# A change to a kernel

A Trainium2 kernel in raw Bass. Each change is traced through the code before it is run; then its result is given, and at the end why.

## The inputs

From the reference program:

~~~python
D_MODEL = 1024
BATCH = 1
SEQ = 256
DEPTH = 2
GRID_W = 64
NA_HEADS = 8
NA_HEAD_DIM = 64
NA_WIDTH = NA_HEADS * NA_HEAD_DIM
NA_KR_MAX = 8
NA_KW = 16
HY_WIDTH = 512
HY_SHORT = 3
HY_POS_BANDS = 16
HY_POS_DIM = 1 + 2 * HY_POS_BANDS
HY_FFN_HIDDEN = 64
HY_DECAY_TARGET = 1e-2
HY_FAST_PCT = 0.3
HY_SLOW_PCT = 1.5
HY_FILTER_SCALE = 0.03
N_BRANCHES = 2
IN_WIDTH = 3 * NA_WIDTH + 3 * HY_WIDTH + N_BRANCHES * D_MODEL
PEER_HEADS = 8
PEER_NKEYS = 128
PEER_N = PEER_NKEYS * PEER_NKEYS
PEER_DKEY = 256
PEER_TOPK = 16
PEER_CHUNK = 128
EPS = 1e-6
kernel_name = "hybrid_na_hyena_peer_encoder"
_drawn_inputs = setup_inputs
def setup_inputs(seed: int = 0) -> dict:
    key = jax.random.key(seed)
    ks = iter(jax.random.split(key, 32))
    def nrm(shape, scale):
        return jax.random.normal(next(ks), shape, jnp.float32) * scale
    return {
        "x": nrm((BATCH, SEQ, D_MODEL), 1.0),
        "norm1_g": 1.0 + nrm((DEPTH, D_MODEL), 0.02),
        "w_in": nrm((DEPTH, D_MODEL, IN_WIDTH), D_MODEL ** -0.5),
        "gate_b": nrm((DEPTH, N_BRANCHES, D_MODEL), 0.02),
        "na_q_g": 1.0 + nrm((DEPTH, NA_HEAD_DIM), 0.02),
        "na_k_g": 1.0 + nrm((DEPTH, NA_HEAD_DIM), 0.02),
        "na_rpb": nrm((DEPTH, NA_HEADS, 2 * NA_KR_MAX - 1, 2 * NA_KW - 1), 0.02),
        "hy_conv_w": nrm((DEPTH, HY_SHORT, 3 * HY_WIDTH), HY_SHORT ** -0.5),
        "hy_conv_b": nrm((DEPTH, 3 * HY_WIDTH), 0.02),
        "hy_w1": nrm((DEPTH, HY_POS_DIM, HY_FFN_HIDDEN), HY_POS_DIM ** -0.5),
        "hy_b1": nrm((DEPTH, HY_FFN_HIDDEN), 0.02),
        "hy_freq": 1.0 + nrm((DEPTH, HY_FFN_HIDDEN), 0.02),
        "hy_w2": nrm((DEPTH, HY_FFN_HIDDEN, HY_FFN_HIDDEN), HY_FFN_HIDDEN ** -0.5),
        "hy_b2": nrm((DEPTH, HY_FFN_HIDDEN), 0.02),
        "hy_w3": nrm((DEPTH, HY_FFN_HIDDEN, 2 * HY_WIDTH), HY_FILTER_SCALE * HY_FFN_HIDDEN ** -0.5),
        "hy_bias": nrm((DEPTH, HY_WIDTH), 1.0),
        "w_up_na": nrm((DEPTH, NA_WIDTH, D_MODEL), NA_WIDTH ** -0.5),
        "w_up_hy": nrm((DEPTH, HY_WIDTH, D_MODEL), HY_WIDTH ** -0.5),
        "w_out": nrm((DEPTH, D_MODEL, D_MODEL), D_MODEL ** -0.5),
        "norm2_g": 1.0 + nrm((DEPTH, D_MODEL), 0.02),
        "peer_wq": nrm((DEPTH, D_MODEL, PEER_HEADS * PEER_DKEY), D_MODEL ** -0.5),
        "peer_subkeys": nrm((DEPTH, PEER_HEADS, 2, PEER_NKEYS, PEER_DKEY // 2), (PEER_DKEY // 2) ** -0.5),
        "peer_u": nrm((DEPTH, PEER_N, D_MODEL), D_MODEL ** -0.5),
        "peer_v": nrm((DEPTH, PEER_N, D_MODEL), D_MODEL ** -0.5),
    }
def setup_inputs(seed=0):
    import zlib
    import numpy as np
    out = dict(_drawn_inputs(seed))
    spreads = {}
    factors = {'gate_b': 8.0,
     'na_q_g': 8.0,
     'na_k_g': 8.0,
     'na_rpb': 8.0,
     'hy_b1': 8.0,
     'hy_freq': 8.0,
     'hy_b2': 8.0,
     'norm2_g': 8.0,
     'peer_wq': 2.918,
     'peer_subkeys': 2.918,
     'peer_u': 3.248,
     'peer_v': 2.905}
    for name, (base, spread) in spreads.items():
        noise = np.random.default_rng([zlib.crc32(name.encode()), seed]).standard_normal(out[name].shape)
        drawn = base * np.exp(spread * noise) if base else spread * noise
        out[name] = __import__('jax').numpy.asarray(drawn.astype(out[name].dtype))
    for name, factor in factors.items():
        out[name] = (out[name] * factor).astype(out[name].dtype)
    return out
~~~

## The kernel

This version passes the check below. Parts that the changes do not touch are left out, as marked.

~~~python
import math
from contextlib import ExitStack
import numpy as np
import concourse.bass as bass
from concourse import mybir
from concourse.alu_op_type import AluOpType as ALU
P = 128
D = 1024
S = 256
DEPTH = 2
GRID_W = 64
ROWS = S // GRID_W
NH = 8
HD = 64
KR_MAX = 8
KW = 16
HW = 512
BANDS = 16
POS = 1 + 2 * BANDS
FFN = 64
PH = 8
NK = 128
TOPK = 16
EPS = 1e-6
KT = D // P
TT = S // P
RING = 4
HT = D // 2
T_QK, T_V, T_HY, T_GATE = 0, 8, 12, 24
T_UP, T_OUT, T_WQ, T_U = 40, 48, 56, 72
T_VT = T_U + NK
TILES = T_VT + NK
GROUPS = TILES // RING
AHEAD = 2
SORTED = 52
ROUTED = 60
FULL, SHORT = 3, 4
CANDS = FULL * TOPK + (TOPK - FULL) * SHORT
ONES = 8
LOW_AT = 80
PACE = 233
TOK = 4
# ... lines 43 to 50 stand in the diff
WARM = 20
F32 = mybir.dt.float32
BF16 = mybir.dt.bfloat16
F32R = mybir.dt.float32r
U32 = mybir.dt.uint32
ACT = mybir.ActivationFunctionType
AX = mybir.AxisListType.X
POOL_TILES = T_VT
LOWEST = -3.0e38
MAGIC = 1.5 * 2.0 ** 23
TWO_PI_HI = 6.28125
TWO_PI_LO = 2.0 * math.pi - TWO_PI_HI
PI_BELOW = 3.1415925
class Signal:
    def __init__(self, sem, per_layer):
        self.sem, self.per_layer = sem, per_layer
    def at(self, layer, count):
        return layer * self.per_layer + count
def encoder_kernel(nc, x_in, stream, subkeys, cols, ffn_cols, w1_in, w2_in, w3_in, skip_in, rpb_in,
                   pos_in, dft_in, decay_in, spread_in, mask_in, mats_in, iota_in, out):
    ctx = ExitStack()
    with ctx:
        def sb(name, shape, dt=F32):
            return ctx.enter_context(nc.sbuf_tensor(name, shape, dt))
        def sem(name):
            return ctx.enter_context(nc.semaphore(name))
        def sig(name, per_layer):
            return Signal(sem(name), per_layer)
        arena_at = (nc.sbuf_base + 31) // 32 * 32
        arena = sb("arena", [P, NK * S])
        ring = sb("ring", [P, RING, D])
        xT = sb("xT", [P, KT, S])
        act_parts = sb("act_parts", [P, 2, KT, S], F32R)
        act_hi, act_lo = act_parts[:, 0, :, :], act_parts[:, 1, :, :]
        w_hi = sb("w_hi", [P, 2 * AHEAD, HT], F32R)
        w_lo = sb("w_lo", [P, 2 * AHEAD, HT], F32R)
        e_hi = sb("e_hi", [P, AHEAD, S], F32R)
        e_lo = sb("e_lo", [P, AHEAD, S], F32R)
        mats = sb("mats", [P, 3, P])
        iota = sb("iota", [P, P])
        iota_k = sb("iota_k", [P, TOPK])
        eps_col = sb("eps_col", [P, 1])
        iota_t = sb("iota_t", [P, NK, 2], BF16)
        cols_sb = sb("cols_sb", [P, DEPTH, N_COLS])
        half_gate_b = sb("half_gate_b", [P, DEPTH, 16])
        v_rms = sb("v_rms", [P, 3, TT])
        norm_tmp = sb("norm_tmp", [P, 3, S])
        soft = sb("soft", [P, 2, 3, TT])
        slotT = sb("slotT", [P, 5, S], BF16)
        table_dummy = sb("table_dummy", [P, 1])
        token_col = sb("token_col", [P, 1])
        place_u = sb("place_u", [P, PH * TOPK], U32)
        weight_u = sb("weight_u", [P, PH * TOPK])
        weights_out = nc.dram_tensor("weights_out", (NK * NK * S, 1), F32, kind="Internal").ap()
# ... lines 105 to 108 left out
        bank = [ctx.enter_context(nc.psum_tensor(f"bank{i}", [P, 512], F32)) for i in range(8)]
# ... lines 110 to 143 left out
        h1, h2, arg, turns = part(61, P), part(62, P), part(63, P), part(64, P)
# ... lines 145 to 170 left out
        pick = part(112, PH * TOPK, TOPK)
        top_s = part(120, 2 * PH, TOPK)
        top_i = part(121, 2 * PH, TOPK, dt=U32)
        top_if = part(122, PH, 2, TOPK)
        place_f = part(123, PH * TOPK)
        best_i = part(123.5, PH, TOPK, dt=U32)
        rank = part(124, 2, PH * TOPK, dt=U32)
        rank_f = part(125, 2, PH * TOPK)
        best_all = part(126, TT, PH * TOPK)
        expd = part(127, TT, PH * TOPK)
# ... lines 181 to 185 left out
        iota_ps = bank[4][:, NK:NK + TOPK]
        index_ps = bank[4][:, S:2 * S].rearrange("p (h s k) -> p h s k", s=2, k=TOPK)
        second_ps = bank[5][:, 0:PH * TOPK].rearrange("p (h k) -> p h k", k=TOPK)
# ... lines 189 to 212 left out
        lo_ready = [sig(f"lo_ready{half}", TILES) for half in range(2)]
# ... lines 214 to 285 left out
        places_made = sem("places_made")
        spread_out = sem("spread_out")
# ... lines 288 to 306 left out
        def _(sp):
            def load(n, slot):
                sp.dma_start(ring[:, slot, :], stream[bass.ds(n, 1), :, :].rearrange("a p n -> (a p) n")
                             ).then_inc(ring_full[slot].sem, 16)
            def refill(turn, slot):
                for half in range(2):
                    sp.wait_ge(lo_ready[half].sem, turn * RING + (slot + 1 - RING))
                load(turn * RING + slot, slot)
            def layer_loads(l):
# ... lines 316 to 328 left out
                def taps(slot):
                    if slot == 0:
                        small(taps_in, spread, spread_in)
                    elif slot == 1:
                        small(taps_in, w3, w3_in[at].rearrange("a p b n -> (a p) b n"))
                    elif slot == 3:
                        small(taps_in, skip[0:1, :], skip_in[at, :])
                        small(taps_in, decay[:, :, :], decay_in)
                for slot in range(RING):
                    refill(l * GROUPS + 1, slot)
                    taps(slot)
                for r in range(ROWS):
                    for slot in (2 * (r % 2), 2 * (r % 2) + 1):
                        refill(l * GROUPS + 2 + r // 2, slot)
                        if slot % 2 == 0:
                            offsets(r)
                small(tables_in, mask, mask_in)
                for slot in range(RING):
                    refill(l * GROUPS + 4, slot)
                    if slot % 2 == 0:
                        two = slice(slot, slot + 2)
                        small(tables_in, dft[:, two, :, :], dft_in[:, two, :, :])
                with sp.Fori(l * GROUPS + 5, (l + 1) * GROUPS) as turn:
                    for slot in range(RING):
                        refill(turn, slot)
            def load_x(b):
                two = slice(2 * b, 2 * b + 2)
                sp.dma_start(xT[:, two, :], x_in[:, two, :]).then_inc(x_loaded[b], 16)
            def load_half(tile, half):
                columns = slice(half * HT, (half + 1) * HT)
                sp.dma_start(ring[:, tile, columns], stream[tile:tile + 1, :, columns].rearrange("a p n -> (a p) n")
                             ).then_inc((head_loaded[tile], ring_full[tile].sem)[half], 16)
            load_half(0, 0)
            load_x(0)
            load_half(1, 0)
            load_x(1)
            load_x(2)
            load_half(0, 1)
            load_x(3)
            load_half(1, 1)
            sp.dma_start(iota[:, :], iota_in).then_inc(iota_in_sbuf, 16)
            sp.dma_start(mats[:, :, :], mats_in).then_inc(mats_loaded, 16)
            load(2, 2)
            load(3, 3)
            for l in range(DEPTH):
                layer_loads(l)
                if l + 1 < DEPTH:
                    for slot in range(RING):
                        refill((l + 1) * GROUPS, slot)
            for b in range(KT // 2):
                two = slice(2 * b, 2 * b + 2)
                sp.wait_ge(x_summed.sem, x_summed.at(DEPTH - 1, b + 1))
                sp.dma_start(out[:, two, :], xT[:, two, :]).then_inc(stored, 16)
            sp.wait_ge(stored, 16 * (KT // 2))
        def low_parts(eng, l, i, tile, halves=(0, 1)):
            for half in halves:
                eng.wait_ge(hi_ready.sem, hi_ready.at(l, i * (2 * RING) + (2 * tile + half + 1)))
                part_ = 2 * (tile % AHEAD) + half
                eng.tensor_tensor(w_lo[:, part_, :], ring[:, tile % RING, half * HT:(half + 1) * HT],
                                  w_hi[:, part_, :].bitcast(F32), ALU.subtract).then_inc(lo_ready[half].sem, 1)
        @block.gpsimd
        def _(pool):
            def low_half(l, tile, half, nr):
                pool.wait_ge(hi_ready.sem, hi_ready.at(l, nr))
                part_ = 2 * (tile % AHEAD) + half
                pool.tensor_tensor(w_lo[:, part_, :], ring[:, tile % RING, half * HT:(half + 1) * HT],
                                   w_hi[:, part_, :].bitcast(F32), ALU.subtract).then_inc(lo_ready[half].sem, 1)
            def pool_layer(l):
                if l:
                    pool.wait_ge(layer_chain, l)
                for half in range(2):
                    for tile in range(AHEAD):
# ... lines 401 to 419 stand in the diff
                        "p a t -> p (a t)"), e_hi[:, n % AHEAD, :].bitcast(F32), ALU.subtract
                        ).then_inc(e_lo_ready.sem, 1)
                expert_low(0, 0)
# ... lines 423 to 439 stand in the diff
            def high_wait(l, i, tile):
                slot = ring_full[tile % RING]
                act.wait_ge(slot.sem, slot.at(l, i * 16 + 16 * (tile // RING + 1)))
                if tile >= AHEAD:
                    act.wait_ge(tile_done.sem, tile_done.at(l, i * RING + (tile + 1 - AHEAD)))
            def high_half(tile, half):
                nc.scalar.activation(w_hi[:, 2 * (tile % AHEAD) + half, :],
                                     ring[:, tile % RING, half * HT:(half + 1) * HT], ACT.Copy
                                     ).then_inc(hi_ready.sem, 1)
            def high_parts(l, i, tile):
                high_wait(l, i, tile)
                for half in range(2):
                    high_half(tile, half)
            act.dma_start(cols_sb[:, :, :], cols).then_inc(cols_in, 16)
            def act_layer(l):
                n_split = [0]
                col = cols_sb[:, l, :]
                def split_next():
                    n = n_split[0]
                    n_split[0] += 1
                    high_parts(l, 0, n)
                def link(ins):
                    steps[0] += 1
                    ins.then_inc(act_chain, 1)
                    act.wait_ge(act_chain, steps[0])
                def root(tmp, src, n, done):
                    nc.scalar.activation(tmp[0:n, 0, :], src, ACT.Sqrt, bias=eps_col[0:n, :]).then_inc(done, 1)
                def load_table(function):
                    nc.scalar.activation(table_dummy[:, :], eps_col[:, :], function)
                def tile_wait(tile):
                    assert n_split[0] == tile + AHEAD
                    split_next()
                def copy_tile(tile, m, dst):
                    tile_wait(tile)
                    nc.scalar.activation(dst, bank[m % 4][:, 0:S], ACT.Copy).then_inc(tile_copied.sem, 1)
                def raw_high(n, k, src):
                    gain = (C_G1, C_G2)[n - 1]
                    nc.scalar.activation(raw_hi[n][:, k, :], src, ACT.Copy,
                                         scale=col[:, gain + k:gain + k + 1]).then_inc(raw_hi_ready.sem, 1)
                def x_pair(b):
                    if l:
                        return delta[b][:, :]
                    return xT[:, 2 * b:2 * b + 2, :].rearrange("p a t -> p (a t)")
                def raw_high_pair(b):
                    if l:
                        act.wait_ge(x_summed.sem, x_summed.at(l - 1, b + 1))
                    else:
                        act.wait_ge(x_loaded[b], 16)
# ... lines 488 to 512 left out
                def first_half(tile):
                    slot = ring_full[tile]
                    if l:
                        act.wait_ge(slot.sem, slot.at(l, 16))
# ... lines 517 to 523 left out
                def second_half(tile):
                    if not l:
                        slot = ring_full[tile]
                        act.wait_ge(slot.sem, slot.at(l, 16))
# ... lines 528 to 530 left out
                def next_halves(tile, between):
                    slot = ring_full[tile]
                    act.wait_ge(slot.sem, slot.at(l, 16))
# ... lines 534 to 683 left out
                def query_low(w, s, first=False):
                    act.wait_ge(tile_done.sem, tile_done.at(l, w * RING + (T_WQ + s + 1)))
                    if not first:
# ... lines 687 to 701 left out
                with act.Fori(2, (T_U - T_WQ) // RING) as w:
# ... lines 703 to 710 left out
                def first_low(i, n):
                    act.wait_ge(tile_done.sem, tile_done.at(l, i * RING + (T_U + n + 1)))
                    nc.scalar.activation(first_lo[:, n % RING, :], bank[n % 4][:, S:2 * S], ACT.Copy
                                         ).then_inc(first_lo_ready.sem, 1)
                def gelu(i, n):
                    act.wait_ge(first_sum.sem, first_sum.at(l, i * RING + (n + 1)))
                    nc.scalar.activation(experts[:, bass.ds(i * RING + n, 1), :].rearrange("p a t -> p (a t)"),
                                         bank[n % 4][:, 0:S], ACT.Gelu_apprx_tanh).then_inc(gelu_done.sem, 1)
                def gelus(first, count):
                    with act.Fori(0, count // RING) as i:
                        for s in range(RING):
                            first_low(i, first + s)
                            high_parts(l, i, T_U + first + s + AHEAD)
                            gelu(i, first + s - 2)
                def expert_high(i, n):
                    nc.scalar.activation(e_hi[:, n % AHEAD, :], experts[:, bass.ds(i * RING + n, 1), :].rearrange(
                        "p a t -> p (a t)"), ACT.Copy).then_inc(e_hi_ready.sem, 1)
                def late_gelu(i, n, to=fresh):
                    act.wait_ge(tile_done.sem, tile_done.at(l, i * RING + (T_U + ROUTED + n + 1)))
                    nc.scalar.activation(u_lo[:, n % 2, :], bank[n % 2][:, S:2 * S], ACT.Copy
                                         ).then_inc(u_lo_ready.sem, 1)
                    high_parts(l, i, T_U + ROUTED + n + AHEAD)
# ... lines 733 to 738 left out
                for n in range(RING):
                    first_low(0, n)
                    high_parts(l, 0, T_U + n + AHEAD)
# ... lines 742 to 744 left out
                for n in range(SORTED - 2 * RING, SORTED):
                    first_low(0, n)
                    high_parts(l, 0, T_U + n + AHEAD)
# ... lines 748 to 761 left out
                with act.Fori(0, TGROUPS // RING) as i:
# ... lines 763 to 770 left out
                def v_parts(i, n):
                    act.wait_ge(tile_done.sem, tile_done.at(l, i * RING + (T_VT + n + 1)))
                    expert_high(i, n + AHEAD)
                    high_parts(l, i, T_VT + n + AHEAD)
# ... lines 775 to 778 left out
                with act.Fori(0, NK // RING - 2) as i:
# ... lines 780 to 803 left out
        def _(dve):
# ... lines 805 to 808 left out
            def dve_layer(l):
# ... lines 810 to 814 left out
                def refine(tmp, src, t, y, n):
                    y0 = tmp[0:n, 1, :]
                    link(V.reciprocal(y0, tmp[0:n, 0, :]))
                    link(V.scalar_tensor_tensor(t, src, EPS, y0, ALU.add, ALU.mult))
                    link(V.scalar_tensor_tensor(t, t, -0.5, y0, ALU.mult, ALU.mult))
                    return V.scalar_tensor_tensor(y, t, 1.5, y0, ALU.add, ALU.mult)
# ... lines 821 to 825 left out
                def add_squares(nr, total, squares):
# ... lines 827 to 829 left out
                    else:
                        dve.wait_ge(sq_used.sem, sq_used.at(l, nr))
                        ins = V.tensor_tensor(total, total, squares, ALU.add)
# ... lines 833 to 873 left out
                def sine_argument(n, b):
                    dve.wait_ge(ffn_done.sem, ffn_done.at(l, n))
                    link(V.tensor_scalar(arg, bank[5][:, 0:P], ffn_col[:, b:b + 1], ffn_col[:, 1:2],
                                         ALU.add, ALU.mult))
                    link(V.tensor_scalar(turns, arg, 1.0 / (2.0 * math.pi), MAGIC, ALU.mult, ALU.add))
                    link(V.tensor_scalar(turns, turns, MAGIC, None, ALU.subtract))
                    link(V.scalar_tensor_tensor(arg, turns, -TWO_PI_HI, arg, ALU.mult, ALU.add))
                    link(V.scalar_tensor_tensor(arg, turns, -TWO_PI_LO, arg, ALU.mult, ALU.add))
# ... lines 882 to 888 left out
                def add_delta(b, dst):
                    dve.wait_ge(delta_done.sem, delta_done.at(l - 1, b + 1))
                    V.tensor_tensor(dst, delta[b][:, :], x_pair(b), ALU.add).then_inc(x_summed.sem, 1)
# ... lines 892 to 921 left out
                V.tensor_tensor(norm_tmp[:, 1, :], norm_tmp[:, 0, :], norm_tmp[:, 1, :], ALU.add
# ... lines 923 to 927 left out
                link(V.scalar_tensor_tensor(v_tmp_ps, v_ms_ps, EPS, v_rms[:, 1, :], ALU.add, ALU.mult))
                link(V.scalar_tensor_tensor(v_tmp_ps, v_tmp_ps, -0.5, v_rms[:, 1, :], ALU.mult, ALU.mult))
                V.scalar_tensor_tensor(v_rms[:, 2, :], v_tmp_ps, 1.5, v_rms[:, 1, :], ALU.add, ALU.mult
# ... lines 931 to 939 left out
                if l == 0:
                    dve.wait_ge(iota_in_sbuf, 16)
                    V.tensor_copy(iota_k[:, :], iota[:, 0:TOPK])
# ... lines 943 to 958 left out
                V.tensor_tensor(w3_sd[:, 0, :], w3[:, 0, :], w3[:, 1, :], ALU.add)
# ... lines 960 to 963 left out
                for n in range(4):
# ... lines 965 to 967 left out
                    if n == 0:
                        link(ins)
                        ins = V.tensor_tensor(filters[0:1, 0, 0, :], filters[0:1, 0, 0, :],
                                              skip[0:1, :], ALU.add)
# ... lines 972 to 975 left out
                for h in range(NH):
                    ins = V.tensor_tensor(bias[:, h, :, :], bias[:, h, :, :],
                                          mask_ps.unsqueeze(1).to_broadcast([P, TT, S]), ALU.add)
                ins.then_inc(bias_ready.sem, 1)
                dve.wait_ge(bias_ready.sem, bias_ready.at(l, 1))
                for ri in range(2):
# ... lines 982 to 984 left out
                    V.tensor_tensor(spectrum[:, ri, 0, :], even, odd, ALU.add)
                    first, second = (odd, even) if ri else (even, odd)
                    V.tensor_tensor(spectrum[:, ri, 1, :], first, second, ALU.subtract).then_inc(spec_ready.sem, 1)
                def conv(n):
                    dve.wait_ge(tile_copied.sem, tile_copied.at(l, 8 + n + 1))
                    w = C_CW + 3 * n
                    link(V.tensor_scalar(u[:, n, :], u_pad[:, n, 1:S + 1], col[:, w + 1:w + 2],
                                         col[:, C_CB + n:C_CB + n + 1], ALU.mult, ALU.add))
                    link(V.scalar_tensor_tensor(u[:, n, :], u_pad[:, n, 0:S], col[:, w:w + 1], u[:, n, :],
                                                ALU.mult, ALU.add))
                    link(V.scalar_tensor_tensor(u[:, n, :], u_pad[:, n, 2:S + 2], col[:, w + 2:w + 3], u[:, n, :],
                                                ALU.mult, ALU.add))
                def head_scores(h):
                    dve.wait_ge(scores_done.sem, scores_done.at(l, h + 1))
                    link(V.scalar_tensor_tensor(scores[:, h % 2, :, :].rearrange("p a t -> p (a t)"),
                                                bank[4 + h % 2][:, :], HD ** -0.5,
                                                bias[:, h, :, :].rearrange("p a t -> p (a t)"),
                                                ALU.mult, ALU.add))
# ... lines 1003 to 1038 left out
                def mixed_halves(ri):
                    dve.wait_ge(z_even_kept.sem, z_even_kept.at(l, ri + 1))
                    dve.wait_ge(zf_done.sem, zf_done.at(l, 2 * ri + 2))
                    first, second = bank[4 + 2 * ri][:, :], bank[5 + 2 * ri][:, :]
                    link(V.tensor_tensor(first, z_even[:, ri, :], second, ALU.add))
# ... lines 1044 to 1052 left out
                def times_spectrum(f, re_out, im_out):
# ... lines 1054 to 1057 left out
                    link(V.tensor_tensor(im_out, prod[:, f, 1, :], im, ALU.add))
                def fold_spectrum():
                    for ri in range(2):
                        first, second = prod[:, 0, ri, :], bank[5 + 2 * ri][:, :]
                        V.tensor_tensor(spec_y[:, ri, ri, :], first, second, ALU.add)
                        ins = V.tensor_tensor(spec_y[:, ri, 1 - ri, :], first, second, ALU.subtract)
# ... lines 1064 to 1073 left out
                def gated_attention(m):
                    up_product(m)
                    V.scalar_tensor_tensor(merged[:, m, :], gates[:, m, :], 1.0, bank[m % 4][:, 0:S],
                                           ALU.add, ALU.mult).then_inc(up_used.sem, 1)
                def gated_sum(m):
                    up_product(8 + m)
                    top = bank[m % 4][:, S:2 * S]
                    link(V.scalar_tensor_tensor(top, gates[:, 8 + m, :], 1.0, bank[m % 4][:, 0:S],
                                                ALU.add, ALU.mult))
                    V.tensor_tensor(top, top, merged[:, m, :], ALU.add).then_inc(merged_sum.sem, 1)
# ... lines 1084 to 1124 left out
                for m in range(8):
                    dve.wait_ge(tile_done.sem, tile_done.at(l, T_OUT + m + 1))
                    mid = bank[4 + m % 4][:, 0:S]
                    V.scalar_tensor_tensor(mid, mid, 0.5, xT[:, m, :], ALU.mult, ALU.add
# ... lines 1129 to 1134 left out
                def add_query(w, s):
                    dve.wait_ge(q_lo_ready.sem, q_lo_ready.at(l, w * RING + (s + 1)))
                    q_ps = bank[s % 4][:, 0:S]
                    V.tensor_tensor(q_ps, q_ps, q_lo[:, s % 2, :], ALU.add).then_inc(q_sum.sem, 1)
                def scale_queries(w, s):
                    add_query(w, s)
                    dve.wait_ge(q_sum.sem, q_sum.at(l, w * RING + (s + 1)))
                    V.tensor_tensor(q2T[:, bass.ds(w * RING + s, 1), :].rearrange("p a t -> p (a t)"),
# ... lines 1143 to 1147 left out
                with dve.Fori(2, (T_U - T_WQ) // RING) as w:
# ... lines 1149 to 1152 left out
                def sum_first():
# ... lines 1154 to 1157 left out
                    V.tensor_tensor(u_ps, u_ps, first_lo[:, n % RING, :], ALU.add).then_inc(first_sum.sem, 1)
# ... lines 1159 to 1164 left out
                for tt in range(TT):
# ... lines 1166 to 1180 left out
                    for a0, a1, n, at in ((0, FULL, TOPK, 0), (FULL, TOPK, SHORT, FULL * TOPK)):
                        grid = [P, PH, a1 - a0, n]
                        link(V.tensor_tensor(cand[:, :, at:at + (a1 - a0) * n].rearrange("p h (a b) -> p h a b", b=n),
                                             sides[:, :, 0, a0:a1].unsqueeze(3).to_broadcast(grid),
                                             second_ps[:, :, 0:n].unsqueeze(2).to_broadcast(grid), ALU.add))
                    worked(150, before_exp)
                    for h in range(PH):
                        c, rest = cand[:, h, :], cand_rest[:, h, :]
                        b0, b1 = (best_all[:, tt, h * TOPK + 8 * j:h * TOPK + 8 * j + 8] for j in range(2))
                        link(V.max(b0, c))
                        V.max_index(best_i[:, h, 0:8], b0, c)
                        link(V.match_replace(rest, b0, c, LOWEST))
                        link(V.max(b1, rest))
                        link(V.max_index(best_i[:, h, 8:16], b1, rest))
                        worked(145, before_exp)
                    flat_i = best_i[:, :, :].rearrange("p h k -> p (h k)")
                    V.tensor_scalar(rank[:, 0, :], flat_i, 4, None, ALU.logical_shift_right)
                    link(V.tensor_scalar(rank[:, 1, :], flat_i, 2, None, ALU.logical_shift_right))
                    V.tensor_copy(place_f[:, :], flat_i)
                    link(V.tensor_copy(rank_f[:, :, :], rank[:, :, :]))
                    first_of, second_of = rank_f[:, 0, :], rank_f[:, 1, :]
                    short_at = float(FULL * TOPK - FULL * SHORT)
                    link(V.scalar_tensor_tensor(first_of, second_of, -short_at / SHORT, first_of, ALU.add, ALU.max))
                    link(V.tensor_scalar(second_of_ps, first_of, -float(SHORT), -short_at, ALU.mult, ALU.add))
                    link(V.scalar_tensor_tensor(second_of_ps, first_of, -float(TOPK), second_of_ps,
                                                ALU.mult, ALU.max))
                    link(V.tensor_tensor(second_of, second_of_ps, place_f[:, :], ALU.add))
                    link(V.tensor_copy(index_ps.rearrange("p h s k -> p (h s) k"), top_i[:, :, :]))
                    worked(450, before_exp)
                    wide = [P, PH, TOPK, TOPK]
                    for side in range(2):
                        shape3 = [P, PH * TOPK, TOPK]
                        link(V.tensor_tensor(pick[:, :, :], rank_f[:, side, :].unsqueeze(2).to_broadcast(shape3),
                                             iota_ps.unsqueeze(1).to_broadcast(shape3), ALU.is_equal))
                        worked(232, before_exp)
                        pick4 = pick[:, :, :].rearrange("p (h k) a -> p h k a", h=PH)
                        link(V.tensor_tensor(pick4, pick4,
                                             index_ps[:, :, side, :].unsqueeze(2).to_broadcast(wide), ALU.mult))
                        worked(232, before_exp)
                        link(V.tensor_reduce(slots[:, tt, side, :], pick[:, :, :], AX, ALU.add))
                        worked(232, before_exp)
                best_v = best_all[:, :, :].rearrange("p t (h k) -> p (t h) k", k=TOPK)
                expd_v = expd[:, :, :].rearrange("p t (h k) -> p (t h) k", k=TOPK)
                shape = [P, TT * PH, TOPK]
                V.tensor_tensor(expd_v, best_v, best_v[:, :, 0:1].to_broadcast(shape), ALU.subtract
                                ).then_inc(best_ready.sem, 1)
                while summed[0] < before_exp + 1:
                    sum_first()
                pending[0] = 0
                dve.wait_ge(expd_ready.sem, expd_ready.at(l, 1))
                den = top_if[:, :, :, :].rearrange("p a b c -> p (a b c)")
                link(V.tensor_reduce(den[:, 0:16], expd_v, AX, ALU.add))
                link(V.reciprocal(den[:, 16:32], den[:, 0:16]))
                for tt in range(TT):
                    ins = V.tensor_tensor(slots[:, tt, 2, :].rearrange("p (h k) -> p h k", k=TOPK),
                                          expd[:, tt, :].rearrange("p (h k) -> p h k", k=TOPK),
                                          den[:, 16 + 8 * tt:24 + 8 * tt].unsqueeze(2).to_broadcast([P, PH, TOPK]),
                                          ALU.mult)
                ins.then_inc(slots_ready.sem, 1)
# ... lines 1240 to 1247 stand in the diff
                                                ALU.mult, ALU.add))
                    link(V.tensor_scalar(flat, flat, float(S), token_col[:, 0:1], ALU.mult, ALU.add))
                    V.tensor_copy(weight_u[:, :], slots[:, 0, 2, :])
                    V.tensor_copy(place_u[:, :], flat).then_inc(places_made, 1)
                def ones(j0, j1, at_most):
                    link(V.memset(experts[:, j0:j1, :], 1.0))
                    worked(27 * (j1 - j0), at_most)
                for j0 in range(ROUTED, LOW_AT, ONES):
                    ones(j0, min(j0 + ONES, LOW_AT), SORTED)
                while summed[0] < SORTED:
                    sum_first()
                pending[0] = 0
                for tt in range(TT):
                    dve.wait_ge(slotT_done.sem, slotT_done.at(l, tt + 1))
                    cols_ = slice(tt * P, (tt + 1) * P)
                    src = bank[6 + tt][:, 0:3 * P].rearrange("p (c t) -> p c t", c=3)
                    rest = bank[6 + tt][:, 3 * P:4 * P]
                    link(V.tensor_copy(slotT[:, 0:3, cols_], src))
                    link(V.tensor_tensor(rest, src[:, 2, :], slotT[:, 2, cols_], ALU.subtract))
                    link(V.tensor_copy(slotT[:, 3, cols_], rest))
                    link(V.tensor_tensor(rest, rest, slotT[:, 3, cols_], ALU.subtract))
                    ins = V.tensor_copy(slotT[:, 4, cols_], rest)
                    link(ins)
                    worked(220, ROUTED)
                link(V.tensor_scalar(weight_ps.bitcast(U32), slotT[:, 2:5, :].rearrange("p c t -> p (c t)").bitcast(U32),
                                     0, None, ALU.bitwise_or))
                V.drain().then_inc(route_done.sem, 1)
                if l:
                    spread_places()
                worked(80, ROUTED)
                for j0 in range(LOW_AT + RING, NK, ONES):
                    ones(j0, min(j0 + ONES, NK), ROUTED)
                def one_hots(i, n):
                    def pair_tokens(c, a, count):
                        return slotT[:, c, bass.ds(i * (RING * TOK) + (n * TOK + 2 * a), count)]
                    def over_keys(c):
                        return pair_tokens(c, 0, TOK).rearrange("p (a t) -> p a t", t=2).unsqueeze(2).to_broadcast(
                            [P, PAIRS, NK, 2])
                    def pair_weights(a):
                        words = weight_ps.rearrange("p (c w) -> p c w", c=3)
                        return words[:, :, bass.ds(i * (RING * PAIRS) + (n * PAIRS + a), 1)].bitcast(BF16)
                    keys = keys_ps.bitcast(BF16).rearrange("p (k t) -> p k t", t=2).unsqueeze(1).to_broadcast(
                        [P, PAIRS, NK, 2])
                    if n:
                        dve.wait_ge(onehot_ready.sem, onehot_ready.at(l, i * RING + n))
                    V.tensor_tensor(onehot_j[:, :, :, :], keys, over_keys(1), ALU.is_equal
                                    ).then_inc(onehot_j_made.sem, 1)
                    V.tensor_tensor(onehot_i[:, n % 2, :, :, :], keys, over_keys(0), ALU.is_equal)
# ... lines 1296 to 1300 left out
                                              pair_weights(a).unsqueeze(2).to_broadcast(wide), ALU.mult)
                    ins.then_inc(onehot_ready.sem, 1)
                def weight_experts(i, n):
                    dve.wait_ge(g_done.sem, g_done.at(l, i * RING + (n + 1)))
                    dve.wait_ge(late_stored.sem, late_stored.at(l, i * RING + (n - n % 2 + 1)))
                    tokens = bass.ds(i * (RING * TOK) + n * TOK, TOK)
                    w = experts[:, :, tokens]
                    V.tensor_tensor(w, w, bank[2 + n % 2][:, :].rearrange("p (t j) -> p j t", t=TOK),
                                    ALU.mult).then_inc(g_used.sem, 1)
                def add_parts(i, n):
                    dve.wait_ge(u_lo_ready.sem, u_lo_ready.at(l, i * RING + (n + 1)))
                    u_ps = bank[n % 2][:, 0:S]
                    V.tensor_tensor(u_ps, u_ps, u_lo[:, n % 2, :], ALU.add).then_inc(u_sum.sem, 1)
                def store_late(i, n, source=fresh):
                    dve.wait_ge(gelu_done.sem, gelu_done.at(l, i * RING + (ROUTED + n + 1)))
                    w = experts[:, bass.ds(i * RING + (ROUTED + n), 1), :].rearrange("p a t -> p (a t)")
                    V.tensor_tensor(w, w, source[n % 2], ALU.mult).then_inc(late_stored.sem, 1)
                def two_groups(i, n, more):
                    weight_experts(i, n)
                    weight_experts(i, n + 1)
                    dve.wait_ge(g_used.sem, g_used.at(l, i * RING + (n + 2)))
                    store_late(i, n + 1)
                    if more:
                        one_hots(i, n + 2)
                    add_parts(i, n + 2)
                    if more:
                        one_hots(i, n + 3)
                    store_late(i, n + 2)
                    add_parts(i, n + 3)
                one_hots(0, 0)
                worked(170, ROUTED)
                one_hots(0, 1)
                while summed[0] < ROUTED:
                    sum_first()
                dve.wait_ge(first_sum.sem, first_sum.at(l, ROUTED))
                link(V.memset(experts[:, LOW_AT:LOW_AT + RING, :], 1.0))
                dve.wait_ge(gelu_done.sem, gelu_done.at(l, ROUTED))
                add_parts(0, 0)
                store_late(0, 0)
                add_parts(0, 1)
                with dve.Fori(0, TGROUPS // RING - 1) as i:
                    for n in (0, 2):
                        two_groups(i, n, True)
                two_groups(0, TGROUPS - 4, True)
                two_groups(0, TGROUPS - 2, False)
                store_late(0, LATE - 3)
                for n in range(LATE - AHEAD, LATE):
                    add_parts(0, n)
                    if n == LATE - AHEAD:
# ... lines 1350 to 1360 stand in the diff
        @block.tensor
        def _(pe):
            T = nc.tensor
            def pe_layer(l):
                def parts_ready(i, tile, half):
                    pe.wait_ge(lo_ready[half].sem, lo_ready[half].at(l, i * RING + (tile + 1)))
                def weights(part_, tile, k):
                    return part_[:, 2 * (tile % AHEAD) + k // 4, (k % 4) * P:(k % 4 + 1) * P]
                def product(out_, tile, j, k, start, stop, parts=(act_hi, act_lo)):
                    hi, lo = parts
                    T.matmul(out_, weights(w_hi, tile, j), hi[:, k, :], start=start, stop=False,
                             skip_group_check=True)
                    T.matmul(out_, weights(w_hi, tile, j), lo[:, k, :], start=False, stop=False,
                             skip_group_check=True)
                    return T.matmul(out_, weights(w_lo, tile, j), hi[:, k, :], start=False, stop=stop,
                                    skip_group_check=True)
                def raw_parts(n):
                    return raw_hi[n], raw_lo[n]
                def contract(out_, i, tile, wait=None, parts=(act_hi, act_lo)):
                    for k in range(KT):
                        if k % 4 == 0:
                            parts_ready(i, tile, k // 4)
                        if wait is not None:
                            wait(k)
                        ins = product(out_, tile, k, k, k == 0, k == KT - 1, parts)
                    return ins
                def wide_tile(out_, i, tile, both, wait=None):
                    for k in range(KT):
                        if k % 4 == 0:
                            parts_ready(i, tile, k // 4)
                        if wait is not None:
                            wait(k)
                        T.matmul(out_[:, 0:2 * S], weights(w_hi, tile, k), both[:, :, k, :],
                                 start=(k == 0), stop=False, skip_group_check=True)
                        ins = T.matmul(out_[:, 0:S], weights(w_lo, tile, k), both[:, 0, k, :],
                                       start=False, stop=(k == KT - 1), skip_group_check=True)
                    ins.then_inc(tile_done.sem, 1)
                def trunk_part(n):
                    def wait(k):
                        pe.wait_ge(raw_ready.sem, raw_ready.at(l, (n - 1) * KT + k + 1))
                    return wait
                def project(tile, m, wait=None, parts=(act_hi, act_lo)):
                    if m >= 4:
                        pe.wait_ge(tile_copied.sem, tile_copied.at(l, m - 3))
                    contract(bank[m % 4][:, 0:S], 0, tile, wait=wait, parts=parts).then_inc(tile_done.sem, 1)
                def mean_square(n):
                    pe.wait_ge(sum_ready.sem, sum_ready.at(l, n))
                    if n == 1:
# ... lines 1409 to 1570 left out
                def up(n, wait=None):
                    for j in (0, 1):
# ... lines 1573 to 1578 left out
                        for k in range(4):
                            if wait is not None:
                                wait(k)
                            first, parts = (0, (attn_hi, attn_lo)) if n < 4 else (4, (act_hi, act_lo))
                            ins = product(bank[m % 4][:, 0:S], T_UP + n, 4 * j + k, first + k, k == 0, k == 3,
# ... lines 1584 to 1621 left out
                with pe.Fori(1, (T_U - T_WQ) // RING) as w:
# ... lines 1623 to 1637 left out
                def u_tile(i, s, first):
                    if first + s >= 4:
                        pe.wait_ge(gelu_done.sem, gelu_done.at(l, i * RING + (first + s - 3)))
                    wide_tile(bank[s % 4], i, T_U + first + s, both_acts)
                def late_tile(i, n):
                    pe.wait_ge(gelu_done.sem, gelu_done.at(l, i * RING + (ROUTED + n - (3 if n < AHEAD else 1))))
                    wide_tile(bank[n % 2], i, T_U + ROUTED + n, both_acts)
# ... lines 1645 to 1651 left out
                def v_tile(i, n):
                    first = i is None and n == 0
                    i = 0 if i is None else i
                    pe.wait_ge(e_lo_ready.sem, e_lo_ready.at(l, i * RING + (n + 1)))
                    for half in range(2):
                        parts_ready(i, T_VT + n, half)
                        if first and half:
                            pe.wait_ge(late_stored.sem, late_stored.at(l, LATE - AHEAD))
                        ins = v_half(n, half, first, False)
# ... lines 1661 to 1664 left out
                with pe.Fori(0, SORTED // RING - 1) as i:
# ... lines 1666 to 1672 left out
                with pe.Fori(0, (ROUTED - SORTED) // RING) as i:
# ... lines 1674 to 1678 left out
                with pe.Fori(0, TGROUPS // RING) as i:
# ... lines 1680 to 1689 left out
                with pe.Fori(0, NK // RING - 2) as i:
# ... lines 1691 to 1698 left out
            def v_half(n, half, first, last):
                part_ = 2 * (n % AHEAD) + half
                for tt in range(TT):
                    tokens = slice(tt * P, (tt + 1) * P)
                    for w_, e_ in ((w_hi, e_hi), (w_lo, e_hi), (w_hi, e_lo)):
                        ins = T.matmul(bank[4 + 2 * half + tt][:, :], e_[:, n % AHEAD, tokens], w_[:, part_, :],
                                       start=first and w_ is w_hi and e_ is e_hi, stop=last and e_ is e_lo,
# ... lines 1706 to 1709 left out
            def v_last(l, n, half):
                if half == 0:
                    pe.wait_ge(e_lo_ready.sem, e_lo_ready.at(l, n + 1))
                pe.wait_ge(lo_ready[half].sem, lo_ready[half].at(l, T_VT + n + 1))
# ... lines 1714 to 1750 left out
def constants():
# ... lines 1752 to 1755 left out
    pos = np.concatenate([t, np.cos(f * w), -np.sin(f * w)], axis=-1).astype(f32)
# ... lines 1757 to 1777 left out
    mats = np.stack([np.eye(P), np.full((P, P), 1.0 / D), heads], axis=1).astype(f32)
# ... lines 1779 to 1790 left out
    up = [by_tiles(w[l]).reshape(4, 2, P, HW).transpose(0, 2, 1, 3).reshape(4, P, D) for w in (w_up_na, w_up_hy)]
# ... lines 1792 to 1796 left out
def kernel(**inputs):
# ... lines 1798 to 1806 left out
    def twice(v):
        return np.concatenate([v, v], axis=1)
    gate_b = a["gate_b"].reshape(DEPTH, 2 * D)
    taps = a["hy_conv_w"].reshape(DEPTH, 3, 12, P).transpose(0, 3, 2, 1).reshape(DEPTH, P, 36)
    cols = np.concatenate([
        column(a["norm1_g"]), column(a["norm2_g"]), column(gate_b),
        np.tile(a["na_q_g"], (1, 2))[:, :, None], np.tile(a["na_k_g"], (1, 2))[:, :, None],
        taps, column(a["hy_conv_b"])], axis=2)
# ... lines 1815 to 1818 left out
    rpb = np.stack([rpb[:, :, :, ROWS - 1 - r:2 * ROWS - 1 - r] for r in range(ROWS)], axis=1)
    arrays = {
        "x_in": a["x"][0].T.reshape(KT, P, S).transpose(1, 0, 2),
        "stream": np.concatenate(tiles, axis=0),
        "subkeys": a["peer_subkeys"].reshape(DEPTH, 2 * PH, NK, P).transpose(0, 3, 1, 2),
        "cols": cols.transpose(1, 0, 2),
        "ffn_cols": twice(np.stack([a["hy_b1"], a["hy_freq"], a["hy_b2"]], axis=2)),
# ... lines 1826 to 1837 left out
~~~

## The check

Each version is built for the chip and then run in the instruction-level simulator with its race detector on. The run must end, and the outputs must be finite and agree with the reference within bounds. A version can fail by a data race, a semaphore race, a deadlock, NaN or inf, wrong values, a read of memory that it has not written, or a refusal by the build. The simulator fills memory that was never written with NaN and refuses most reads of bytes that still belong to an earlier tile.

## Change 1, to the kernel above

~~~diff
--- before.py
+++ after.py
@@ -43,8 +43,7 @@
 PAIRS = TOK // 2
 TGROUPS = S // TOK
 LATE = NK - ROUTED
-SPREAD_AT = 92
-SPREAD_TILES = 32
+SPREAD_AT, SPREAD_END = 40, 76
 C_G1, C_G2, C_GB, C_QG, C_KG, C_CW, C_CB = 0, 8, 16, 32, 33, 34, 70
 N_COLS = 82
 QUAD = P // 4
@@ -401,19 +400,9 @@
                         low_half(l, tile, half, AHEAD * half + tile + 1)
                 for tile in range(AHEAD, RING):
                     low_parts(pool, l, 0, tile)
-                first_turns = POOL_TILES // RING if l == 0 else (T_U + SPREAD_AT) // RING
-                with pool.Fori(1, first_turns) as i:
+                with pool.Fori(1, POOL_TILES // RING) as i:
                     for s in range(RING):
                         low_parts(pool, l, i, s)
-                if l:
-                    pool.wait_ge(places_made, 1)
-                    for n in range(T_U + SPREAD_AT, POOL_TILES):
-                        low_parts(pool, l, 0, n)
-                        if n % 2 == 0:
-                            slot = (n - T_U - SPREAD_AT) // 2
-                            pool.indirect_dma_start(
-                                weights_out, bass.IndirectOffsetOnAxis(ap=place_u[:, slot:slot + 1], axis=0),
-                                weight_u[:, slot:slot + 1], None).then_inc(spread_out, 16)
                 def expert_low(i, n):
                     pool.wait_ge(e_hi_ready.sem, e_hi_ready.at(l, i * RING + (n + 1)))
                     pool.tensor_tensor(e_lo[:, n % AHEAD, :], experts[:, bass.ds(i * RING + n, 1), :].rearrange(
@@ -423,17 +412,32 @@
                 expert_low(0, 1)
                 low_parts(pool, l, 0, T_VT, [1])
                 low_parts(pool, l, 0, T_VT + 1, [1])
-                def v_low(i, n):
-                    expert_low(i, n + AHEAD)
-                    low_parts(pool, l, i, T_VT + n + AHEAD, [1])
-                with pool.Fori(0, NK // RING - 1) as i:
-                    for s in range(RING):
-                        v_low(i, s)
+                def expert_lows(first, turns):
+                    with pool.Fori(0, turns) as i:
+                        for s in range(RING):
+                            expert_low(i, first + s)
+                def spread_slot(slot, add):
+                    pool.indirect_dma_start(
+                        weights_out, bass.IndirectOffsetOnAxis(ap=place_u[:, slot:slot + 1], axis=0),
+                        weight_u[:, slot:slot + 1], None, compute_op=ALU.add if add else ALU.bypass
+                        ).then_inc(spread_out, 16)
+                if l == 0:
+                    expert_lows(AHEAD, NK // RING - 1)
+                else:
+                    expert_lows(AHEAD, SPREAD_AT // RING)
+                    pool.wait_ge(places_made, 1)
+                    for n in range(SPREAD_AT, SPREAD_END):
+                        expert_low(0, n + AHEAD)
+                        slot = n - SPREAD_AT
+                        if slot and slot % TOPK == 0:
+                            pool.wait_ge(spread_out, 16 * slot)
+                        spread_slot(slot, slot >= TOPK)
+                    expert_lows(SPREAD_END + AHEAD, (NK - SPREAD_END) // RING - 1)
                 for n in range(NK - RING, NK - AHEAD):
-                    v_low(0, n)
+                    expert_low(0, n + AHEAD)
             for l in range(DEPTH):
                 pool_layer(l)
-            pool.wait_ge(spread_out, 16 * ((NK - SPREAD_AT) // 2))
+            pool.wait_ge(spread_out, 16 * (SPREAD_END - SPREAD_AT))
         @block.scalar
         def _(act):
             steps = [0]
@@ -1240,8 +1244,8 @@
                 dve.wait_ge(slots_ready.sem, slots_ready.at(l, 1))
                 worked(250, SORTED)
                 def spread_places():
+                    rest_ps = bank[6][:, 3 * P:4 * P]
                     flat = top_if[:, :, :, :].rearrange("p a b c -> p (a b c)")[:, 0:PH * TOPK]
-                    rest_ps = bank[6][:, 3 * P:4 * P]
                     link(V.tensor_tensor(rest_ps, identity, iota[:, :], ALU.mult))
                     link(V.tensor_reduce(token_col[:, :], rest_ps, AX, ALU.add))
                     link(V.scalar_tensor_tensor(flat, slots[:, 0, 1, :], float(NK), slots[:, 0, 0, :],
@@ -1350,11 +1354,12 @@
                         dve.wait_ge(lo_ready[0].sem, lo_ready[0].at(l, POOL_TILES))
                     low_parts(V, l, 0, POOL_TILES + n - (LATE - AHEAD), [0])
                     store_late(0, n, last_fresh)
+                dve.wait_ge(lo_ready[1].sem, lo_ready[1].at(l, T_VT + AHEAD))
                 with dve.Fori(0, NK // RING - 1) as i:
                     for s in range(RING):
-                        low_parts(V, l, i, T_VT + s + AHEAD, [0])
+                        low_parts(V, l, i, T_VT + s + AHEAD)
                 for n in range(TILES - RING + AHEAD, TILES):
-                    low_parts(V, l, 0, n, [0])
+                    low_parts(V, l, 0, n)
                 V.drain().then_inc(layer_chain, 1)
             for l in range(DEPTH + 1):
                 dve_layer(l)
~~~

### Trace

1. The diff, hunk by hunk.
 - Constants: `SPREAD_AT, SPREAD_END = 40, 76` replace 92 and `SPREAD_TILES = 32`.
 - Pool, before the V phase: the `Fori` runs to `POOL_TILES // RING` in both layers. The `places_made` wait and 18 scatters leave this place.
 - Pool, V phase: `v_low` (e_lo plus w_lo half 1) becomes `expert_low` alone. Layer 1 gains 36 scatters to `weights_out`, with add from slot 16, and touches `place_u`, `weight_u`, `places_made` and `spread_out`.
 - Pool end: it waits for 16 * 36.
 - Vector: the `rest_ps` assignment moves one line.
 - Vector, V phase: a new wait on `lo_ready[1]`, then both halves of each `w_lo` tile.

2. Tile arithmetic before the V phase. `T_U` = 72, `T_VT` = 72 + 128 = 200, `POOL_TILES` = 200. Tiles 0..3 are done by hand, and `Fori(1, 50)` covers 4..199. Previously layer 1 covered 4..163 in the loop and 164..199 unrolled, so the count of 200 per half is unchanged. The closing `low_parts(pool, l, 0, T_VT, [1])` and its neighbour bring `lo_ready[1]` to 202.

3. Does Vector cover exactly the half-1 tiles that Pool gives up? `Fori(0, 31)` with s = 0..3 uses tile 202 + s + 4i: trip 0 gives 202..205, trip 15 gives 262..265, trip 30 gives 322..325. `range(TILES - RING + AHEAD, TILES)` is 326, 327. So 126 tiles join the 202 and make 328 = `TILES`. Each waits for `hi_ready` 8i + 2 * tile + half + 1; for tile 202, half 1, that is 406, after half 0 at 405. ScalarE produces them in this order. The counts close.

4. Two engines now increment `lo_ready[1]`. Can a wait for 203 be met by the wrong increment? Vector first runs `dve.wait_ge(lo_ready[1].sem, lo_ready[1].at(l, T_VT + AHEAD))`, which is 202 in layer 0 and 530 in layer 1. Pool's last increment of the layer is therefore in before Vector's first. In the other direction, `V.drain().then_inc(layer_chain, 1)` follows Vector's 328th, and Pool starts layer 1 with `pool.wait_ge(layer_chain, l)`. Both hand-overs are ordered. The same wait orders Pool's write of `w_lo` parts 1 and 3 before Vector overwrites them.

5. May Vector overwrite `w_lo` part 1 while TensorE reads it? For tile 202 the write waits for `hi_ready`. That increment comes from `high_parts`, after `high_wait` saw `tile_done` reach 201, so tile 200's matmuls are finished. The ring slot is refilled by SP only after both `lo_ready` counts. This closes for a middle tile and the last.

6. Pool's expert sequence. Layer 0: `expert_lows(2, 31)` gives n = 2..125, then 126 and 127. Layer 1: `expert_lows(2, 10)` gives 2..41; the unrolled part gives 42..77; `expert_lows(78, 12)` gives 78..125, since (128 - 76) / 4 - 1 = 12; then 126 and 127. Every index occurs once in order. `n % AHEAD` holds inside the loops because RING is even. The wait on `e_hi_ready` carries the `tile_done` wait of `v_parts` for the e_lo buffer.

7. Can Pool and another engine block each other? Pool waits on `places_made` after n = 41. Vector issues `spread_places()` before its one-hots and late experts, hence before its V-phase loop, and needs nothing of Pool's V phase there. The waits on `spread_out` depend on DMAs alone. While Pool stalls, TensorE, ScalarE and Vector stall behind e_lo, then continue. No cycle.

8. Semaphore values of the scatter. At slot 16 Pool waits for 256 when exactly 16 DMAs have been issued, all incrementing by 16; at slot 32 it waits for 512 after 32. The end waits for 576 after 36. Each threshold is the full sum of the issued DMAs, so partial counts cannot satisfy it. `place_u` and `weight_u` have their own SBUF and are written once, under `if l:`, before `places_made`; the later reads find them intact.

9. Can two scatters in flight hit the same row? Slots 0..15 are one head's selections, 16..31 the next head's. The place is (j * 128 + i) * 256 + token, at most about 4.19 million, exact in fp32. Different partitions have different tokens, and slots of one head are different pairs. Across heads a pair may repeat, and the waits at 16 and 32 separate the heads. The Trainium skill's DMA page says nothing holds the bytes of an accumulating DMA between its read and its write, and that duplicates in one DMA lose additions; neither situation arises. It also assigns accumulation to the GpSimd queue, which is the queue here.

10. Moving `rest_ps` above `flat` changes no bytes and no order; both are only views.

11. What does an add read? `compute_op=ALU.add` for slots 16..35 reads `weights_out[place]` and adds. `weights_out` is `kind="Internal"`, with 128 * 128 * 256 = 4,194,304 rows. Its printed writers before the first add are the bypass scatters of slots 0..15, at most 16 * 128 = 2048 rows. No printed line zeroes it; lines 105 to 108 and other parts are left out and could touch it, but the diff adds no fill. The earlier scatters had `None` and no compute operation, so they only wrote and the question did not exist.

12. Following one add: slot 16, token 0 goes to head 1's best expert. Head 0's 16 pairs for token 0 are the only rows of that token written before. With 16,384 pairs, a match is rare, so nearly all 128 rows of the first add have never been written. The destination operand is then the simulator's NaN fill, and NaN + weight is stored. The accumulating DMA is thus a reader of unwritten DRAM. Nothing printed reads `weights_out` afterwards, so the output in `xT` would stay right; only the treatment of this read decides.

13. Weighing. The hand-over of half 1 and its semaphores closes on the new `lo_ready[1]` wait. The one fault on the printed lines is the read side of the add at slot 16 onwards, present on every schedule. The forecast is a refused read of never-written memory. NaN met on the way is the near alternative, and a pass remains possible if a DMA's accumulate escapes that check or an unseen line fills the tensor.

Verdict before the run: it reads memory that it has not written, or goes out of bounds (chance of passing: 45 in 100).

### Result

The version passed the check. It also gave the right result on a Trainium2 chip.

## Why change 1 passed

A near version failed with a data race:

~~~text
RaceCondition: Single-core race (core 0)
READ(weights_out) without proper synchronization with prior op WRITE(weights_out) that updates spread_out to 16, but this READ only waited on spread_out >= 0. Both are SDMA packets (numbered per (queue, engine) ring, over the whole run, in the order their producers registered them): prior is packet #0 on SWDGE queue 0 (qPoolDynamic) engine 3; current is packet #21 on SWDGE queue 0 (qPoolDynamic) engine 3: same ring (engine 3), but no packet from #0 up to (not including) #21 carries DMB, and a bit on the later packet itself orders nothing before it. Remedy: DMB on the earlier packet (or one bet [cut]
[cut]
~~~

From that version to this one:

~~~diff
--- before.py
+++ after.py
@@ -429,5 +429,8 @@
                     for n in range(SPREAD_AT, SPREAD_END):
                         expert_low(0, n + AHEAD)
-                        spread_slot(n - SPREAD_AT, n % 2)
+                        slot = n - SPREAD_AT
+                        if slot and slot % TOPK == 0:
+                            pool.wait_ge(spread_out, 16 * slot)
+                        spread_slot(slot, slot >= TOPK)
                     expert_lows(SPREAD_END + AHEAD, (NK - SPREAD_END) // RING - 1)
                 for n in range(NK - RING, NK - AHEAD):
~~~

The easiest break was an adding scatter meeting an earlier scatter on the same row. `spread_slot` sends slots 0..15 as bypass and later ones as add. Slots sharing a head name distinct pairs, and partitions name distinct tokens, but two heads may pick the same expert for one token. `pool.wait_ge(spread_out, 16 * slot)` closes this: it demands 256 before slot 16 and 512 before slot 32, the full sum of everything issued, so all earlier rows have landed.

The near version had `spread_slot(n - SPREAD_AT, n % 2)` and no wait. Its message names a READ of `weights_out` that waited on `spread_out >= 0` after the WRITE that raises it to 16, which is slot 0. The pair being packets #0 and #21 suggests likely slot 21, in the next head, repeating a row of slot 0. The message states the deciding rule: sharing a ring does not order the two packets when no packet from the earlier one up to the later one carries DMB. The Trainium skill's DMA page agrees, requiring the first DMA's full completion semaphore before a dependent one.

The other risk, two writers of `lo_ready[1]`, is closed by `dve.wait_ge(lo_ready[1].sem, lo_ready[1].at(l, T_VT + AHEAD))` within a layer and by Pool's `pool.wait_ge(layer_chain, l)` between layers. Nothing printed reads `weights_out` except the adds themselves, so its contents cannot reach `out` on those lines.

The trace in hindsight. Step 13 went wrong; step 11 only noted that no printed line fills `weights_out` and that a line left out might. Step 12 said "The destination operand is then the simulator's NaN fill, and NaN + weight is stored", and step 13 turned this into a refused read. Two things were assumed unchecked: that an accumulate's read of its `kind="Internal"` DRAM destination is refused like a compute engine's read, and that its operand is NaN. The run refused nothing. Whether the bytes were filled or the read escapes the check, the result does not tell.

The printed code did show that the only users of `weights_out` are the scatters, so even a NaN there has no printed path to `xT` or `out`. Step 12 noticed this and step 13 still let the fill outweigh it. Steps 8 and 9 had the real risk right: repeated pairs across heads and the waits at 256 and 512. The counts in steps 2 to 6, including 202, 530, 328 and 406, recount correctly.

To carry over. When indirect scatters gain an accumulate, find which of them can name the same row and check that a wait for the full semaphore sum of all earlier ones stands between those groups. Follow the scattered tensor to a reader that feeds an output before ranking its initial contents as a cause of wrong values there; a read of memory that the kernel has not written is a separate way to fail.
